# A change to a kernel

A Trainium2 kernel in raw Bass. Each change is traced through the code before it is run; then its result is given, and at the end why.

## The inputs

From the reference program:

~~~python
D_MODEL = 1024
BATCH = 1
SEQ = 128
DEPTH = 1
DEC_BATCH = 1
DEC_SEQ = 512
PAST_LEN = 256
GRID_W = 64
D_ATTN = D_MODEL // 2
HEAD_DIM = 64
N_HEADS_A = D_ATTN // HEAD_DIM
WIN_ROWS = 8
WIN_COLS = 16
D_POOL = D_MODEL // 4
POOL_WINDOWS = (2, 4, 8, 16)
POOL_GROUP_DIM = D_POOL // len(POOL_WINDOWS)
D_CONV = D_MODEL // 4
CONV_WIDTH = 31
D_MIX = D_ATTN + D_POOL + D_CONV
D_IN = 3 * D_ATTN + D_POOL + 2 * D_CONV
N_EXPERTS = 16
N_GROUPS = 4
EXPERTS_PER_GROUP = N_EXPERTS // N_GROUPS
TOP_K = 2
D_FF = 512
EPS = 1e-6
kernel_name = "hybrid_natten_pool_conformer_moe_diffusion_step"
_drawn_inputs = setup_inputs
def setup_inputs(seed: int = 0) -> dict:
    key = jax.random.key(seed)
    ks = jax.random.split(key, 32)
    def nrm(k, shape, s):
        return jax.random.normal(k, shape, jnp.float32) * s
    return {
        "x_prompt": nrm(ks[0], (BATCH, SEQ, D_MODEL), 1.0),
        "x_sample": nrm(ks[1], (DEC_BATCH, DEC_SEQ, D_MODEL), 1.0),
        "cache_k": nrm(ks[2], (DEC_BATCH, DEPTH, PAST_LEN, N_HEADS_A, HEAD_DIM), 1.0),
        "cache_v": nrm(ks[3], (DEC_BATCH, DEPTH, PAST_LEN, N_HEADS_A, HEAD_DIM), 1.0),
        "c": nrm(ks[4], (DEC_BATCH, D_MODEL), 1.0),
        "c_ctx": nrm(ks[5], (D_MODEL,), 1.0),
        "w_ada": nrm(ks[6], (DEPTH, D_MODEL, 6 * D_MODEL), 0.5 * D_MODEL ** -0.5),
        "b_ada": nrm(ks[7], (DEPTH, 6 * D_MODEL), 0.02),
        "norm1_g": 1.0 + nrm(ks[8], (DEPTH, D_MODEL), 0.1),
        "norm2_g": 1.0 + nrm(ks[9], (DEPTH, D_MODEL), 0.1),
        "w_in": nrm(ks[10], (DEPTH, D_MODEL, D_IN), D_MODEL ** -0.5),
        "w_out": nrm(ks[11], (DEPTH, D_MIX, D_MODEL), D_MIX ** -0.5),
        "rpb": nrm(ks[12], (DEPTH, N_HEADS_A, 2 * WIN_ROWS - 1, 2 * WIN_COLS - 1), 0.1),
        "pool_w": nrm(ks[13], (DEPTH, len(POOL_WINDOWS), POOL_GROUP_DIM, POOL_GROUP_DIM), POOL_GROUP_DIM ** -0.5),
        "pool_scale": 1.0 + nrm(ks[14], (DEPTH, D_POOL), 0.1),
        "conv_w": nrm(ks[15], (DEPTH, CONV_WIDTH, D_CONV), CONV_WIDTH ** -0.5),
        "conv_b": nrm(ks[16], (DEPTH, D_CONV), 0.02),
        "conv_ln_g": 1.0 + nrm(ks[17], (DEPTH, D_CONV), 0.1),
        "conv_ln_b": nrm(ks[18], (DEPTH, D_CONV), 0.02),
        "conv_pw_w": nrm(ks[19], (DEPTH, D_CONV, D_CONV), D_CONV ** -0.5),
        "conv_pw_b": nrm(ks[20], (DEPTH, D_CONV), 0.02),
        "w_router": nrm(ks[21], (D_MODEL, N_EXPERTS), D_MODEL ** -0.5),
        "b_router": nrm(ks[22], (N_EXPERTS,), 0.01),
        "moe_w_gate": nrm(ks[23], (DEPTH, N_EXPERTS, D_MODEL, D_FF), D_MODEL ** -0.5),
        "moe_w_up": nrm(ks[24], (DEPTH, N_EXPERTS, D_MODEL, D_FF), D_MODEL ** -0.5),
        "moe_w_down": nrm(ks[25], (DEPTH, N_EXPERTS, D_FF, D_MODEL), D_FF ** -0.5),
        "final_g": 1.0 + nrm(ks[26], (D_MODEL,), 0.1),
    }
def setup_inputs(seed=0):
    import zlib
    import numpy as np
    out = dict(_drawn_inputs(seed))
    spreads = {}
    factors = {'cache_k': 3.01,
     'rpb': 8.0,
     'pool_scale': 2.688,
     'conv_b': 6.061,
     'conv_ln_g': 2.879,
     'conv_ln_b': 6.258,
     'conv_pw_b': 8.0}
    for name, (base, spread) in spreads.items():
        noise = np.random.default_rng([zlib.crc32(name.encode()), seed]).standard_normal(out[name].shape)
        drawn = base * np.exp(spread * noise) if base else spread * noise
        out[name] = __import__('jax').numpy.asarray(drawn.astype(out[name].dtype))
    for name, factor in factors.items():
        out[name] = (out[name] * factor).astype(out[name].dtype)
    return out
~~~

## The kernel

This version passes the check below. Parts that the changes do not touch are left out, as marked.

~~~python
from contextlib import ExitStack
import numpy as np
import concourse.bass as bass
from concourse import mybir
from concourse.alu_op_type import AluOpType as ALU
ACT = mybir.ActivationFunctionType
F32 = mybir.dt.float32
U32 = mybir.dt.uint32
I32 = mybir.dt.int32
AX = mybir.AxisListType
P = 128
D = 1024
KD = D // P
NCTX = 128
NLAT = 512
NTOK = NLAT + NCTX
TT = NTOK // P
# ... lines 18 to 23 left out
NE, NG, EPG = 16, 4, 4
# ... lines 25 to 37 left out
EXTRA = 32
WIDE = 2
VISIT = [0, 1, 12, 2, 6, 7, 13, 3, 8, 9, 14, 4, 10, 11, 15, 5]
def held(c):
    return P if c > 96 else 96 if c > 64 else 64
def most_overflow():
    left, n = 2 * NTOK, 0
    for least in sorted(c + 1 + EXTRA * (p == WIDE) for p, c in enumerate(CAP)) + [P] * (2 * NTOK // P):
        if left < least:
            return n
        left, n = left - least, n + 1
MAXOV = most_overflow()
MAXOV += MAXOV % 2
NT = NE + MAXOV + 2
# ... lines 52 to 58 stand in the diff
CO, _o = {}, 0
for _n, _w in CW:
    CO[_n] = (_o, _o + _w)
    _o += _w
# ... lines 63 to 111 left out
def fill_plan(evacuation):
    plan = [(("vec",), "D")]
# ... lines 114 to 135 left out
    for i in range(1, TT + LAG):
        if 1 < i < TT:
            plan.append((("wo", i, 0), "D"))
        if i >= LAG:
            plan += [(("hT", i - LAG, 0), "A"), (("hT", i - LAG, 1), "A")]
        if i < TT:
            plan.append((("wo", i, 1), "D"))
        if i >= TT:
# ... lines 144 to 150 stand in the diff
STEPS = PAIRS + 3
BESIDE = {0: [("pw", 0)], 1: [("pw", 1)], 2: [("pwc",)], 3: [("ada", 9)], 4: [("adT", 9)], 15: [("modT",)],
          PAIRS + 1: [("Sc", 0), ("Sc", 1)], PAIRS + 2: [("wo", 0, 0)]}
PLAN = fill_plan(False)
TAKEN = fill_plan(True)
NTH = {key: n for n, (key, _) in enumerate(PLAN)}
# ... lines 157 to 176 left out
def build(nc, t):
    ctx = ExitStack()
    def sb(name, shape, dt=F32):
# ... lines 180 to 182 left out
    bank = [ctx.enter_context(nc.psum_tensor(f"bank{i}", [P, 512], F32)) for i in range(8)]
# ... lines 184 to 186 left out
    rb = sb("rb", [P, 16952])
    rc = sb("rc", [P, KD * NTOK])
    re = sb("re", [P, 5440])
# ... lines 190 to 193 left out
    adr = sb("adr", [P, P])
    mod = sb("mod", [P, 6, 2, KD])
# ... lines 196 to 203 left out
    wts = sb("wts", [P, 2, TT])
# ... lines 205 to 207 left out
    def K(name):
        return cst[:, CO[name][0]:CO[name][1]]
    def V(name):
        return (vecT if name in dict(VR) else cwT)[:, VO[name][0]:VO[name][0] + VO[name][1]]
    ident = K("ident")
    hT = ra[:, :].rearrange("p (k n) -> p k n", k=KD)
    bc = ra[:, 0:4096].rearrange("p (b n) -> p b n", b=4)
# ... lines 215 to 227 left out
    pts = cuts[11].rearrange("p (b n) -> p b n", b=2)
    hT0 = cuts[9].rearrange("p (k n) -> p k n", k=KD)
    ckr = cuts[10][:, 0:1024].rearrange("p (j n) -> p j n", j=2)
    odd = rb[:, 0:12288].rearrange("p (q n) -> p q n", q=3)
# ... lines 232 to 240 stand in the diff
    junk = re[:, 2048:3072]
    junk2 = ra[:, 4096:5120]
    e0, e1, e2, e3 = 2 * LC, 2 * LC + 2 * NTOK, 2 * LC + 2 * NTOK + 2 * NACC, 2 * LC + 4 * NTOK + 2 * NACC
    yc = re[:, 0:e0].rearrange("p (m n) -> p m n", m=2)
    sg = re[:, e0:e1].rearrange("p (m n) -> p m n", m=2)
    acc = re[:, e1:e2].rearrange("p (m n) -> p m n", m=2)
# ... lines 247 to 254 left out
    yo = re[:, 0:2048].rearrange("p (b n) -> p b n", b=2)
    gs = re[:, 2048:3072].rearrange("p (b n) -> p b n", b=2)
    hidT = re[:, 3072:4096].rearrange("p (b f n) -> p b f n", b=2, f=FC)
    wset = [[slots[:, s, :] for s in EVEN], [odd[:, q, :] for q in range(3)]]
    fy = slots[:, :, :].rearrange("p a b -> p (a b)")[:, 0:2 * TT * D].rearrange("p (c k n) -> p c k n", c=TT, k=2)
# ... lines 260 to 267 stand in the diff
    S = {n: sem(n) for n in """cst_in rest_in w3_in vec_in cw_in small_in poolw_in cachek_in cachev_in rpb_in rpad_out rwin_out raw_in bc_in bc2_in
        psum_full evac_a evac_d cond_zero cond_ready ssq_ready ms_ready sqrt_ready xn_ready mod_ready h_ready h0_ready
# ... lines 270 to 277 stand in the diff
    w_odd = [sem(f"w_odd{i}") for i in range(3)]
    x_in = [sem(f"x_in{i}") for i in range(TT)]
    h2_out = [sem(f"h2_out{i}") for i in range(2)]
    xg_in = [sem(f"xg_in{i}") for i in range(2)]
    y_out = [sem(f"y_out{i}") for i in range(2)]
    fy_in = [sem(f"fy_in{i}") for i in range(TT)]
    def chained(eng, name):
        n = [0]
        def link(ins):
            n[0] += 1
            ins.then_inc(S[name], 1)
            eng.wait_ge(S[name], n[0])
        return link
    def filled(eng, *key):
        eng.wait_ge(S["psum_full"], NTH[key] + 1)
        return bank[BANK[key]]
    def emptied(eng, *key):
        eng.wait_ge(S["evac_a" if WHO[key] == "A" else "evac_d"], TURN[key])
# ... lines 296 to 303 left out
    def ge(eng, s, n):
        if not (isinstance(n, int) and n <= 0):
            eng.wait_ge(S[s] if isinstance(s, str) else s, n)
# ... lines 307 to 320 left out
    def turn(i, b):
        return 2 * i + b if isinstance(i, int) else NE
    def place(n):
        return VISIT[n] if n < NE else n
# ... lines 325 to 336 left out
    def y_stored(i, b):
        if isinstance(i, int):
            return stored(b, 2 * i + b) + 16 * max(0, i - NE // 2)
        return i * 16 + (stored(b, NE) - 16 * (NE // 2))
    block = ctx.enter_context(nc.Block())
    @block.sync
    def _(sp):
        sp.dma_start(cst[:, 0:P], t["consts"][:, 0:P]).then_inc(S["cst_in"], 16)
        for n, (key, _) in enumerate(LOADS):
# ... lines 346 to 363 left out
            if kind == "ada":
                src = t["w_ada"][0].rearrange("(k p) n -> p k n", p=P)[:, :, 512 * j:512 * j + 512]
            elif kind == "in":
                src = t["w_in"][0].rearrange("(k p) n -> p k n", p=P)[:, :, 512 * j:min(512 * j + 512, 2304)]
            else:
                src = t["w_out"][0].rearrange("(k p) n -> p k n", p=P)[:, 4 * j:4 * j + 4, :]
            if n == 13:
# ... lines 371 to 374 left out
                for c in (96, 64):
                    at_q = [q for q in range(NE) if held(CAP[q]) == c]
                    rest = t["yd"][at_q[0] * P:(at_q[-1] + 1) * P, :].rearrange("(q p) n -> p q n", p=P)[c:P]
                    sp.dma_start(rest, cuts[11][0:P - c, :].unsqueeze(1).to_broadcast([P - c, len(at_q), D])).then_inc(
                        S["zeros_out"], 16)
            k, w = src.shape[1], src.shape[2]
            if key == ("in", 3):
                dst = slots[:, SLOT[n], :].rearrange("p (k n) -> p k n", k=KD)
                sp.dma_start(dst[:, 0:2], src[:, 0:2]).then_inc(S["w3_in"], 16)
                sp.dma_start(dst[:, 2:KD], src[:, 2:KD]).then_inc(w_slot[SLOT[n]], 16)
                continue
            sp.dma_start(slots[:, SLOT[n], 0:k * w].rearrange("p (k n) -> p k n", k=k), src).then_inc(w_slot[SLOT[n]], 16)
# ... lines 387 to 394 left out
        for q in range(3):
            sp.wait_ge(S["psum_full"], NTH[LOADS[NLOAD - 3 + q][1]] + 1)
            load(0, q, 0)
            if q == 0:
                emptied(sp, "aT", 4)
                load(1, 0, 1)
                for r in (1, 2):
                    src = t["w_ada"][0].rearrange("(k p) n -> p k n", p=P)[:, :, 512 * (9 + r):512 * (10 + r)]
                    sp.dma_start(odd[:, r, :].rearrange("p (k n) -> p k n", k=KD), src).then_inc(w_odd[r], 16)
        for r in (1, 2):
            sp.wait_ge(S["psum_full"], NTH["ada", 9 + r] + 1)
            if r == 2:
                for b in range(2):
# ... lines 408 to 415 stand in the diff
                if isinstance(tile, int) and tile == WTILE:
                    sp.wait_ge(S["more_y_evac"], 1)
                    for q in range(4):
                        sp.dma_start(t["yd"][MORE * P:MORE * P + EXTRA, 256 * q:256 * q + 256],
                                     yo2[32 * q:32 * q + 32, :]).then_inc(S["more_out"], 16)
                return
            row = place(tile) * P
            for h in range(2):
                sp.dma_start(t["yd"][row:row + 64, 512 * h:512 * h + 512],
                             yo[64 * h:64 * h + 64, b, 0:512]).then_inc(y_out[b], 16)
            if held(cap(tile)) == 96:
                for q in range(4):
                    sp.dma_start(t["yd"][row + 64:row + 96, 256 * q:256 * q + 256],
                                 yo[32 * q:32 * q + 32, b, 512:768]).then_inc(y_out[b], 16)
        for tile in range(NE - 2):
# ... lines 431 to 433 left out
            at_n = 1 + MAXOV + place(tile + 2) - 2
            e = sp.value_load(oi[0:1, at_n:at_n + 1], min_val=0, max_val=NE - 1)
            sp.wait_ge(S["gu_full"], tile * 4 + 2)
            load(b, 0, e)
            sp.wait_ge(S["gu_full"], tile * 4 + 4)
            load(b, 1, e)
            sp.wait_ge(S["y_full"], tile * 2 + 2)
# ... lines 441 to 443 left out
        def load_more(b, tile, n):
            at_n = slice(n + 1, n + 2) if isinstance(n, int) else bass.ds(n + 1, 1)
            e = sp.value_load(oi[0:1, at_n], min_val=0, max_val=NE - 1)
            sp.wait_ge(S["gu_full"], tile * 4 + 2)
            load(b, 0, e)
            sp.wait_ge(S["gu_full"], tile * 4 + 4)
            load(b, 1, e)
            sp.wait_ge(S["y_full"], tile * 2 + 2)
# ... lines 452 to 482 left out
    def _(act):
        link = chained(act, "act_chain")
        sc = nc.scalar
        def evac(out, in_, func=ACT.Copy, last=True, **kw):
            ins = sc.activation(out, in_, func, **kw)
            if last:
                ins.then_inc(S["evac_a"], 1)
        o = 0
        for name, rows in VR:
            src = t[name]
            if len(src.shape) == 2:
                src = src[0]
# ... lines 495 to 607 left out
        for m in range(2):
            evac(mT[:, 4 + m, NLAT:NTOK], b[:, m * P:(m + 1) * P], ACT.Identity, last=m == 1,
                 scale=V("pool_scale")[:, m:m + 1])
# ... lines 611 to 680 left out
        def xt_out(i, b):
            c = cap(turn(i, b))
            act.wait_ge(S["xt_full"], i * 4 + (2 * b + 1))
            ge(act, "gu_full", i * 8 + (4 * b - 4))
            sc.activation(xt[:, b, 0:4, 0:c], bank[0][:, :].rearrange("p (k n) -> p k n", k=4)[:, :, 0:c],
                          ACT.Copy).then_inc(S["xt_evac_a"], 1)
        def tiles(i, b):
            c = cap(turn(i, b))
            wide = turn(i, b) == WTILE
            n = c + EXTRA * wide
            ge(act, "hid_done", i * 4 + (2 * b - 2))
            for h in range(2):
                act.wait_ge(S["gu_full"], i * 8 + (4 * b + (2 if small(turn(i, b)) else h + 1)))
                if small(turn(i, b)):
                    sc.activation(gs[:, b, P * h:P * h + P], bank[2][:, P * h:P * h + P], ACT.Silu).then_inc(S["silu_done"], 1)
                    continue
                if wide:
                    sc.activation(gs2[:, 2 * h:2 * h + 2], halves(bank[2 + h], n)[:, :, P:n], ACT.Silu)
                sc.activation(halves(gs[:, b, 2 * c * h:], c), halves(bank[2 + h], n)[:, :, 0:c],
                              ACT.Silu).then_inc(S["silu_done"], 1)
            xt_out(i + b, 1 - b)
            if turn(i, b) == WTILE - 1:
# ... lines 703 to 711 stand in the diff
            if small(turn(i, b)):
                act.wait_ge(S["hidT_full"], smalls(turn(i, b)))
# ... lines 714 to 738 stand in the diff
    @block.vector
    def _(dve):
        link = chained(dve, "dve_chain")
        v = nc.vector
        def evac(out, in_):
            v.tensor_copy(out, in_).then_inc(S["evac_d"], 1)
# ... lines 745 to 753 left out
        def mean_of(i):
# ... lines 755 to 760 left out
            v.tensor_scalar(ss[:, 0, i:i + 1], ss[:, 0, i:i + 1], 1.0 / D, EPS, ALU.mult, ALU.add).then_inc(S["ms_ready"], 1)
# ... lines 762 to 827 left out
            emptied(dve, "S", 8 * tile + 7)
# ... lines 829 to 852 left out
        def add_mixed(i, hf):
# ... lines 854 to 856 left out
            cols = slice(512 * hf, 512 * hf + 512)
# ... lines 858 to 911 left out
        def beats(values, groups, out):
            w = 16 * groups
            mine = values.rearrange("p (g e) -> p g e", g=groups).unsqueeze(3).to_broadcast([P, groups, 4, 4])
# ... lines 915 to 949 left out
        ex, rk, ofs, jt, row, til, ov, tt_, sl = (q10[:, q] for q in range(9))
# ... lines 951 to 956 left out
        rank, rows = ranks[:, 0:n], ranks[:, n:]
# ... lines 958 to 963 left out
        v.tensor_tensor(firsthot, three(sel2[:, 0:n])[:, :, 0:2], K("tok").unsqueeze(2).to_broadcast([P, TT, 2]),
                        ALU.mult).then_inc(S["tiles_hot"], 1)
# ... lines 966 to 971 left out
        tab = room[:, 0:48].rearrange("p (t e) -> p t e", t=3)
# ... lines 973 to 1015 left out
        link(v.scalar_tensor_tensor(tt_, tt_, float(NE), bs, ALU.add, ALU.subtract))
        link(v.tensor_tensor(tt_, tt_, ov, ALU.mult))
        link(v.tensor_tensor(til, bs, tt_, ALU.add))
        link(v.tensor_scalar(ov, ov, -1.0, 1.0, ALU.mult, ALU.add))
        link(v.scalar_tensor_tensor(ov, rk, float(P), ov, ALU.is_ge, ALU.mult))
        link(v.scalar_tensor_tensor(row, ov, -float(P), row, ALU.mult, ALU.add))
# ... lines 1022 to 1032 stand in the diff
        tv = pa_[:, 64:64 + MAXOV * NE].rearrange("p (j e) -> p j e", j=MAXOV)
        jj = K("iota")[:, 0:MAXOV].unsqueeze(2).to_broadcast([P, MAXOV, NE])
        def row16(ap):
            return ap.unsqueeze(1).to_broadcast([P, MAXOV, NE])
# ... lines 1037 to 1048 left out
        for k in range(2):
            link(v.tensor_tensor(tmp, aff, hot[:, k], ALU.mult))
            link(v.tensor_reduce(wts[:, k, :], three(tmp), AX.X, ALU.add))
        link(v.tensor_tensor(pf[:, 1, 0:TT], wts[:, 0, :], wts[:, 1, :], ALU.add))
# ... lines 1053 to 1064 stand in the diff
            ge(dve, "gu_full", i * 8 + (4 * b - 4))
            v.tensor_copy(xt[:, b, 4:8, 0:c],
                          bank[1][:, :].rearrange("p (k n) -> p k n", k=4)[:, :, 0:c]).then_inc(S["xt_evac_d"], 1)
# ... lines 1068 to 1074 stand in the diff
        def tiles(i, b):
            c = cap(turn(i, b))
            wide = turn(i, b) == WTILE
            n = c + EXTRA * wide
            ge(dve, "y_full", i * 4 + (2 * b - 2))
            for h in range(2):
                dve.wait_ge(S["silu_done"], i * 4 + (2 * b + h + 1))
                dve.wait_ge(S["gu_full"], i * 8 + (4 * b + (4 if small(turn(i, b)) else h + 3)))
                if small(turn(i, b)):
                    cols = slice(P * h, P * h + P)
                    v.tensor_tensor(hid[:, b, cols], gs[:, b, cols], bank[3][:, cols], ALU.mult).then_inc(S["hid_done"], 1)
# ... lines 1086 to 1088 left out
                v.tensor_tensor(hidT[:, b, 2 * h:2 * h + 2, 0:c], halves(gs[:, b, 2 * c * h:], c),
                                halves(bank[6 + h], n)[:, :, 0:c], ALU.mult).then_inc(S["hid_done"], 1)
            if small(turn(i, b)):
                dve.wait_ge(S["hidT_full"], smalls(turn(i, b)))
                v.tensor_copy(hidT[:, b, 1:FC:2, 0:64],
# ... lines 1094 to 1109 stand in the diff
            v.tensor_scalar(ss[:, 0, c:c + 1], ss[:, 0, c:c + 1], 1.0 / D, EPS, ALU.mult, ALU.add).then_inc(S["ms3_ready"], 1)
        def inverse(c):
            dve.wait_ge(S["sqrt3_ready"], c + 1)
            v.reciprocal(ss[:, 2, c:c + 1], ss[:, 1, c:c + 1]).then_inc(S["rms3_ready"], 1)
        def finished(c):
# ... lines 1115 to 1138 stand in the diff
        finished(TT - 1)
    @block.gpsimd
    def _(pool):
        link = chained(pool, "pool_chain")
# ... lines 1143 to 1147 left out
        for name, rows in VR2:
            src = t[name]
            if len(src.shape) == 2:
                src = src[0]
            o = VO[name][0]
            pool.dma_start(cwrow[o:o + rows, :], src.rearrange("(a p) -> a p", p=P)).then_inc(S["cw_in"], 16)
# ... lines 1154 to 1164 left out
        g.memset(re[:, 0:e0], 0.0).then_inc(S["pads_ready"], 1)
        def modulation(vec, a=0, n=KD):
            emptied(pool, "adT", 2 * vec + (a + n) // 4 - 1)
            m = mod[:, vec, :, a:a + n]
            def both(rows):
# ... lines 1170 to 1185 left out
        flat = t["rwin"].rearrange("q h a w -> (q h a w)")
# ... lines 1187 to 1225 left out
        def row(vec, who):
            r = (2 * vec + who) * KD
            return t["modr"][r:r + KD, :].rearrange("a b -> (a b)").unsqueeze(0).to_broadcast([P, D])
# ... lines 1229 to 1241 left out
        pool.dma_start(t["modr"][0:48, :], mrow).then_inc(S["mrow_out"], 16)
        pool.wait_ge(S["mrow_out"], 16)
        for q, (vec, who) in enumerate(((0, 1), (0, 0), (2, 1), (1, 1))):
            pool.dma_start(bc[:, q, :], row(vec, who)).then_inc(S["bc_in"], 16)
        emptied(pool, "aT", 4)
        for q, vec in enumerate((2, 1)):
            pool.dma_start(bc2[:, q, :], row(vec, 0)).then_inc(S["bc2_in"], 16)
        for i in range(TT):
            if i < TT - 1:
                pool.wait_ge(S["hn_ready"], i + 1)
                g.tensor_tensor(h2[:, i % 2, :], h2[:, i % 2, :], bc[:, 3, :], ALU.add).then_inc(S["h2_ready"], 1)
                pool.wait_ge(S["h2_ready"], i + 1)
            else:
                pool.wait_ge(S["h2_last"], 1)
            pool.dma_start(t["h2d"][i * P:(i + 1) * P, :], h2[:, i % 2, :]).then_inc(h2_out[i % 2], 16)
        def gate_rows():
# ... lines 1258 to 1265 stand in the diff
            c, at_n = P, bass.ds(tile, 1)
            if isinstance(tile, int):
                c, at_n = cap(tile), slice(place(tile), place(tile) + 1)
            g.tensor_copy(gi[:, b:b + 1], ridx[:, at_n]).then_inc(S["gi_ready"], 1)
            pool.wait_ge(S["gi_ready"], tile - 1)
            pool.sem_inc(S["gi_seen"], 1)
            g.indirect_dma_start(xg[0:c, b, :], None, t["h2d"],
                                 bass.IndirectOffsetOnAxis(ap=gi[0:c, b:b + 1], axis=0)).then_inc(xg_in[b], 16)
        modulation(5)
        for b in range(2):
# ... lines 1276 to 1287 stand in the diff
        def overflow(i, b):
            tiles(i, b)
            pool.wait_ge(xg_in[b], i * 16 + 32)
# ... lines 1291 to 1295 left out
        for c in range(TT):
            for k in range(2):
                g.indirect_dma_start(fy[:, c, k, :], None, t["yd"],
                                     bass.IndirectOffsetOnAxis(ap=slot_u[:, k, c:c + 1], axis=0)).then_inc(fy_in[c], 16)
        pool.wait_ge(S["vcache_out"], 16)
    @block.tensor
    def _(pe):
        mm = nc.tensor.matmul
        def take(*key):
            if PRIOR[key] is not None:
                emptied(pe, *PRIOR[key])
            return bank[BANK[key]]
        def give(ins):
            ins.then_inc(S["psum_full"], 1)
# ... lines 1310 to 1477 left out
        def score(pair):
            tile, m = pair // 4, pair % 4
            rows = [slice(64 * u, 64 * u + 64) for u in range(2)]
# ... lines 1481 to 1537 left out
        def logits(last):
            b = take("lgT", last)
            for k in range(KD):
                for q in (k % 4,) if last else range(4):
                    tok = slice((TT - 1) * P, TT * P) if last else slice(q * P, (q + 1) * P)
# ... lines 1543 to 1583 left out
        pe.wait_ge(S["tiles_hot"], 1)
        for e in range(2):
            b = take("first", e)
            pe.wait_ge(S["rows_hot"], e + 1)
# ... lines 1588 to 1593 stand in the diff
            b = take("table")
            pe.wait_ge(S["tiles_hot"], 2)
# ... lines 1596 to 1602 stand in the diff
                pe.wait_ge(xg_in[b], i * 16 + 16)
                ge(pe, "xt_evac_a", i * 2 + b)
                ge(pe, "xt_evac_d", i * 2 + b)
            c = cap(turn(i, b))
            for q in range(4):
                ins = nc.tensor.transpose(bank[hf][:, q * P:q * P + c], xg[0:c, b, 4 * hf + q:D:KD], ident[0:c, 0:c])
            ins.then_inc(S["xt_full"], 1)
# ... lines 1610 to 1615 left out
        def gate_up(q, w, rows, n):
            parts = 1 if n >= P else 2
            m = P // parts
            for h in range(2):
# ... lines 1620 to 1625 left out
                ins.then_inc(S["gu_full"], 1)
        def gate_up_small(to, w, rows):
            for k in range(KD):
                for h in range(2):
                    ins = mm(to[64 * h:64 * h + 64, 0:256], rows[:, k, 0:64], w[:, k, 256 * h:256 * h + 256],
                             start=k == 0, stop=k == KD - 1)
                    if k == KD - 1:
                        ins.then_inc(S["gu_full"], 1)
# ... lines 1634 to 1653 left out
        def tiles(i, b):
            c = cap(turn(i, b))
            wide = turn(i, b) == WTILE
            rows = xt[:, b, :, :]
            n = c + EXTRA * wide
            w = weights(i, b, 0)
            pe.wait_ge(S["xt_evac_a"], i * 2 + (b + 1))
            pe.wait_ge(S["xt_evac_d"], i * 2 + (b + 1))
            if wide:
                pe.wait_ge(S["more_xt_evac"], 1)
            if turn(i, b) == WTILE + 1:
                pe.wait_ge(S["more_y_evac"], 1)
            if small(turn(i, b)):
                gate_up_small(bank[2], w, rows)
                gate_up_small(bank[3], weights(i, b, 1), rows)
            else:
                gate_up(2, w, rows, n)
# ... lines 1671 to 1687 stand in the diff
                    ins = nc.tensor.transpose(bank[6 + h][:, 0:P], hid[:, b, P * h:P * h + P], ident)
                ins.then_inc(S["hidT_full"], 1)
            xT(i + b, 1 - b, 1)
            if turn(i, b) == WTILE - 1:
                pe.wait_ge(S["xt_evac_a"], i * 2 + (b + 2))
                pe.wait_ge(S["more_in"], 16)
                for q in range(KD):
                    ins = nc.tensor.transpose(bank[0][:, EXTRA * q:EXTRA * q + EXTRA], xg2[:, q:D:KD],
                                              ident[0:EXTRA, 0:EXTRA])
# ... lines 1697 to 1703 stand in the diff
                pe.wait_ge(S["sel_evac_d"], 1)
            ht = hidT[:, b]
            def later():
                if small(turn(i, b)):
# ... lines 1708 to 1715 stand in the diff
                pe.wait_ge(S["hid_done"], i * 4 + (2 * b + 1))
            if held(c) == P:
                down_rows(0, wd, ht, later).then_inc(S["y_full"], 1)
                if wide:
                    down_quarters(bank[2], wd, hidT2).then_inc(S["more_y"], 1)
                down_rows(1, wd, ht, None).then_inc(S["y_full"], 1)
            elif held(c) == 96:
                down_halves(bank[4], wd, ht, 0, 512, (0, 1, 2, 3), later).then_inc(S["y_full"], 1)
                down_quarters(bank[5], wd, ht[:, :, 64:96]).then_inc(S["y_full"], 1)
# ... lines 1725 to 1748 stand in the diff
        "w_out", "rpb", "pool_w", "pool_scale", "conv_w", "conv_b", "conv_ln_g", "conv_ln_b", "conv_pw_w",
        "conv_pw_b", "w_router", "b_router", "moe_w_gate", "moe_w_up", "moe_w_down", "final_g"]
_OUTS = [("y_prompt", (1, NCTX, D)), ("y_sample", (1, NLAT, D)), ("new_k", (1, 1, NCTX, H, DH)),
         ("new_v", (1, 1, NCTX, H, DH))]
_SCRATCH = [("h2d", (NTOK, D)), ("yd", (BIG * P, D)), ("modr", (64, P)), ("rpad", (120, 48)), ("rwin", (8, H, 8, 48))]
# ... lines 1754 to 1763 left out
    for name, shape in _OUTS:
        t[name] = nc.dram_tensor(f"out_{name}", shape, F32, kind="ExternalOutput").ap()
    for name, shape in _SCRATCH:
# ... lines 1767 to 1770 left out
~~~

## The check

Each version is built for the chip and then run in the instruction-level simulator with its race detector on. The run must end, and the outputs must be finite and agree with the reference within bounds. A version can fail by a data race, a semaphore race, a deadlock, NaN or inf, wrong values, a read of memory that it has not written, or a refusal by the build. The simulator fills memory that was never written with NaN and refuses most reads of bytes that still belong to an earlier tile.

## Change 1, to the kernel above

~~~diff
--- before.py
+++ after.py
@@ -52,7 +52,7 @@
 MORE = NE + MAXOV
 BIG = MORE + 1
 WTILE = VISIT.index(WIDE)
-FIRST = 2
+FIRST = 3
 RING = 6
 CW = [("ident", P), ("tri", P), ("ones", P), ("iota", P), ("tok", TT), ("tie", 16),
       ("edge", 32), ("invw", 2), ("mask", 3 * 256), ("thr", 8), ("fold", 16), ("caps", NE - 2)]
@@ -144,7 +144,7 @@
             plan += [(("lgT", i - TT), "A"), (("lg", i - TT), "A")]
     for j in (10, 11):
         plan += [(("ada", j), "A"), (("adT", j), "A")]
-    plan += [(("rank",), "D"), (("first", 0), "D"), (("first", 1), "D"), (("table",), "D"), (("gateT",), "A")]
+    plan += [(("rank",), "D"), (("first", 0), "D"), (("first", 1), "D"), (("gateT",), "A"), (("table",), "D")]
     return plan
 LAG = 2
 PAIRS = 2 * H
@@ -232,9 +232,8 @@
     bc2 = rb[:, 12288:14336].rearrange("p (b n) -> p b n", b=2)
     h2 = rb[:, 14336:16384].rearrange("p (b n) -> p b n", b=2)
     rowhot = rb[:, 12288:12288 + 10 * P].rearrange("p (b n) -> p b n", b=10)
-    tilehot = rb[:, 13568:13568 + 10 * NT].rearrange("p (b n) -> p b n", b=10)
+    tilehot = rb[:, 15616:15616 + 20 * NT].rearrange("p (b s n) -> p b s n", b=10, s=2)
     firsthot = rb[:, 14100:14110].rearrange("p (a e) -> p a e", e=2)
-    before = rb[:, 13568 + 10 * NT:13568 + 10 * NT + (TT + 1) * NE]
     up, s1, s2 = (rc[:, i * 2 * LP:(i + 1) * 2 * LP].rearrange("p (m n) -> p m n", m=2) for i in range(3))
     mT = rc[:, :].rearrange("p (k n) -> p k n", k=KD)
     xn = re[:, 0:2048].rearrange("p (b n) -> p b n", b=2)
@@ -260,8 +259,14 @@
     xg2 = ra[0:EXTRA, 3072:4096]
     gs2, hidT2 = (ra[:, o:o + P].rearrange("p (f n) -> p f n", f=FC) for o in (4352, 4608))
     yo2 = ra[:, 4736:4992]
-    diag = rb[:, 14336:14336 + 2 * TT * P].rearrange("p (k c n) -> p k c n", k=2, c=TT)
+    g_half = rb[:, 14336:15360].rearrange("p (s n) -> p s n", s=2)
+    tabs = rb[:, 15360:15360 + 6 * NT + 2]
+    tab_row, tab_half, tab_quarter = (tabs[:, 2 * NT * q:2 * NT * q + 2 * NT].rearrange("p (s n) -> p s n", s=2)
+                                      for q in range(3))
+    tab_more = tabs[:, 6 * NT:6 * NT + 2]
     picked = rb[:, 15616:15616 + NTOK]
+    g_quarter = rb[:, 16256:16768].rearrange("p (s n) -> p s n", s=2)
+    scale = re[:, 4096:5120]
     ylast = ra[:, 3072:4096]
     pa_, pb_ = ra[:, 4096:4416], ra[:, 4416:4736]
     rw = re[:, 5120:5440]
@@ -270,8 +275,8 @@
         pads_ready rpad_ready ones_ready tap_done df_ready sq_ready sd_ready yn_ready
         act_ready bm_ready smax_done pv_done spread_ready mixed_ready o_free expc_done mrow_out kcache_out vcache_out
         ssq2_ready ms2_ready sqrt2_ready hn_ready h2_ready h2_last tiles_hot rows_hot route_ready ridx_ready oi_ready
-        xt_full xt_evac_a xt_evac_d gu_full silu_done hid_done hidT_full hidT_evac_a hidT_evac_d y_full y_evac_a y_evac_d bcend_in
-        sel_ready sel_full sel_evac_a sel_evac_d diag_ready sum_ready x2_ready ssq3_ready ms3_ready sqrt3_ready rms3_ready out_ready out_done
+        xt_full xt_evac_a xt_evac_d gu_full silu_done hid_done hidT_full hidT_evac_a hidT_evac_d y_full y_left y_right bcend_in
+        sel_ready sel_full sel_evac_a sel_evac_d tab_ready scale_ready sum_ready x2_ready ssq3_ready ms3_ready sqrt3_ready rms3_ready out_ready out_done
         more_in more_xt more_xt_evac more_y more_y_evac more_out
         zeros_ready zeros_out moe_stored over_stored gi_seen xg_seen gi_ready dve_chain pool_chain act_chain""".split()}
     w_slot = [sem(f"w_slot{i}") for i in range(3)]
@@ -408,8 +413,8 @@
                     sp.wait_ge(xg_in[b], 16)
             load(1, r, 1)
         def store(b, tile):
-            sp.wait_ge(S["y_evac_a"], tile + 1)
-            sp.wait_ge(S["y_evac_d"], tile + 1)
+            sp.wait_ge(S["y_left"], tile + 1)
+            sp.wait_ge(S["y_right"], tile + 1)
             if not isinstance(tile, int) or held(cap(tile)) == P:
                 row = place(tile) * P if isinstance(tile, int) else tile * P
                 sp.dma_start(t["yd"][bass.ds(row, P), :], yo[:, b, :]).then_inc(y_out[b], 16)
@@ -703,9 +708,6 @@
                 act.wait_ge(S["more_xt"], 1)
                 sc.activation(xt[:, 1 - b, :, P:P + EXTRA], bank[0][:, 0:256].rearrange("p (k n) -> p k n", k=KD),
                               ACT.Copy).then_inc(S["more_xt_evac"], 1)
-            if turn(i, b) == 0:
-                b_ = filled(act, "gateT")
-                evac(adr[0:16, :], b_[0:16, 0:P])
             if turn(i, b) == 1:
                 act.wait_ge(S["sel_full"], 1)
                 sc.activation(picked[:, 0:512], bank[4][:, :], ACT.Copy).then_inc(S["sel_evac_a"], 1)
@@ -714,25 +716,15 @@
                 ge(act, "y_full", i * 4 + (2 * b - 2))
                 sc.activation(hidT[:, b, 0:FC:2, 0:64], bank[6][:, 0:P].rearrange("p (f n) -> p f n", f=2),
                               ACT.Copy).then_inc(S["hidT_evac_a"], 1)
-            act.wait_ge(S["y_full"], i * 4 + (2 * b + 1))
-            ge(act, y_out[b], y_stored(i, b))
-            w = 256 if held(c) == 64 else 512
-            if turn(i, b) == NE - 1:
-                sc.activation(ylast[:, 0:512], bank[4][:, :], ACT.Copy).then_inc(S["y_evac_a"], 1)
-                act.wait_ge(S["y_full"], 2 * NE)
-                sc.activation(ylast[:, 512:D], bank[5][:, :], ACT.Copy).then_inc(S["y_evac_d"], 1)
-            else:
-                sc.activation(yo[:, b, 0:w], bank[4][:, 0:w], ACT.Copy).then_inc(S["y_evac_a"], 1)
-            if wide:
-                act.wait_ge(S["more_y"], 1)
-                sc.activation(yo2, bank[2][:, 0:256], ACT.Copy).then_inc(S["more_y_evac"], 1)
+        b = filled(act, "gateT")
+        evac(adr[0:16, :], b[0:16, 0:P])
         xt_out(0, 0)
         act.wait_ge(S["xt_full"], 2)
         sc.activation(xt[:, 0, 4:8, 0:P], bank[1][:, :].rearrange("p (k n) -> p k n", k=4), ACT.Copy).then_inc(S["xt_evac_d"], 1)
         over_tiles(act, tiles)
         sc.activation(ss[:, 1, 0:1], ss[:, 1, 0:1], ACT.Sqrt)
         for d in range(TT):
-            act.wait_ge(S["x2_ready"], d + 1)
+            act.wait_ge(S["x2_ready"], 2 * d + 2)
             sc.activation(fy[:, d, 1, :], x[:, d, :], ACT.Square, accum_out=ss[:, 0, d:d + 1]).then_inc(S["ssq3_ready"], 1)
             act.wait_ge(S["ms3_ready"], d + 1)
             sc.activation(ss[:, 1, d:d + 1], ss[:, 0, d:d + 1], ACT.Sqrt).then_inc(S["sqrt3_ready"], 1)
@@ -1022,11 +1014,13 @@
         link(v.scalar_tensor_tensor(til, ov, float(MORE - WIDE), til, ALU.mult, ALU.add))
         link(v.scalar_tensor_tensor(sl, til, float(P), row, ALU.mult, ALU.add))
         link(v.tensor_copy(slot_u[:, :, :], sl))
-        th = tilehot.rearrange("p (k c) n -> p k c n", k=2)
+        th = tilehot.rearrange("p (k c) s n -> p k c s n", k=2)[:, :, :, 1]
+        for b in range(2):
+            dve.wait_ge(h2_out[b], 16 * (3 - b))
         link(v.tensor_tensor(th, K("iota")[:, 0:NT].unsqueeze(1).unsqueeze(1).to_broadcast([P, 2, TT, NT]),
                              til.unsqueeze(3).to_broadcast([P, 2, TT, NT]), ALU.is_equal))
-        v.tensor_tensor(th, th, K("tok").unsqueeze(1).unsqueeze(3).to_broadcast([P, 2, TT, NT]),
-                        ALU.mult).then_inc(S["tiles_hot"], 1)
+        v.tensor_tensor(tilehot.rearrange("p (k c) s n -> p k c s n", k=2)[:, :, :, 0], th,
+                        K("tok").unsqueeze(1).unsqueeze(3).to_broadcast([P, 2, TT, NT]), ALU.mult)
         rows_of(row)
         names = room[:, 968:968 + 1 + MAXOV + 14]
         link(v.tensor_copy(names[:, 0:1], upto[:, 15:16]))
@@ -1053,12 +1047,11 @@
         link(v.reciprocal(pf[:, 1, 8:8 + TT], pf[:, 1, 0:TT]))
         for k in range(2):
             link(v.tensor_tensor(wts[:, k, :], wts[:, k, :], pf[:, 1, 8:8 + TT], ALU.mult))
-        for b in range(2):
-            dve.wait_ge(h2_out[b], 16 * (3 - b))
-        v.tensor_tensor(diag, ident.unsqueeze(1).unsqueeze(1).to_broadcast([P, 2, TT, P]),
-                        wts[:, :, :].unsqueeze(3).to_broadcast([P, 2, TT, P]), ALU.mult).then_inc(S["diag_ready"], 1)
+        v.tensor_tensor(th, th, wts[:, :, :].unsqueeze(3).to_broadcast([P, 2, TT, NT]), ALU.mult).then_inc(S["tiles_hot"], 1)
         b = filled(dve, "table")
         evac(ridx[:, 2:NT], b[:, 2:NT])
+        v.tensor_scalar(tab_row[:, 0], b[:, 0:NT], float(NLAT), None, ALU.is_ge)
+        v.tensor_copy(tab_row[:, 1], b[:, NT:2 * NT]).then_inc(S["tab_ready"], 1)
         def xt_out(i, b):
             c = cap(turn(i, b))
             dve.wait_ge(S["xt_full"], i * 4 + (2 * b + 2))
@@ -1068,7 +1061,6 @@
         def selection():
             mine = ov
             link(v.tensor_scalar(mine, til, float(VISIT[-1]), None, ALU.is_equal))
-            link(v.tensor_tensor(mine, mine, wts[:, :, :], ALU.mult))
             hots = rowhot.rearrange("p (k i) n -> p k i n", k=2)
             link(v.tensor_tensor(hots, hots, mine.unsqueeze(3).to_broadcast([P, 2, TT, P]), ALU.mult))
             v.tensor_tensor(hots[:, 0], hots[:, 0], hots[:, 1], ALU.add).then_inc(S["sel_ready"], 1)
@@ -1094,16 +1086,49 @@
                               bank[7][:, 0:P].rearrange("p (f n) -> p f n", f=2)).then_inc(S["hidT_evac_d"], 1)
             if turn(i, b) == 1:
                 dve.wait_ge(S["sel_full"], 1)
+                link(v.tensor_copy(tabs[:, 2 * NT:6 * NT + 2], bank[5][:, P:P + 4 * NT + 2]))
                 v.tensor_copy(picked[:, 512:NTOK], bank[5][:, 0:P]).then_inc(S["sel_evac_d"], 1)
             xt_out(i + b, 1 - b)
             if turn(i, b) == 0:
                 selection()
-            if turn(i, b) == NE - 1:
-                return
+            if turn(i, b) == 0:
+                dve.wait_ge(S["bcend_in"], 16 * 8)
+                dve.wait_ge(S["tab_ready"], 1)
+                for rows in (bc, g_half, g_quarter):
+                    link(v.tensor_tensor(rows[:, 0], rows[:, 0], rows[:, 1], ALU.subtract))
+            at_n = place(turn(i, b)) if turn(i, b) < NE else i * 2 + b
+            left, right = {P: ((tab_row, bc, 512),) * 2, 96: ((tab_half, g_half, 512), (tab_quarter, g_quarter, 256)),
+                           64: ((tab_half, g_half, 256),) * 2}[held(c)]
+            def gates(to, tab, rows, n):
+                return v.scalar_tensor_tensor(scale[:, to:to + n], rows[:, 0, 0:n], tab_at(tab, 0), rows[:, 1, 0:n],
+                                              ALU.mult, ALU.add)
+            def tab_at(tab, s):
+                return tab[:, s, bass.ds(at_n, 1)]
+            ge(dve, "y_left", i * 2 + b)
+            ge(dve, "y_right", i * 2 + b)
+            if held(c) == 96:
+                gates(0, *left)
+                gates(512, *right).then_inc(S["scale_ready"], 1)
+            else:
+                gates(0, left[0], left[1], 2 * left[2]).then_inc(S["scale_ready"], 1)
+            dve.wait_ge(S["scale_ready"], i * 2 + (b + 1))
+            out = ylast if turn(i, b) == NE - 1 else yo[:, b, :]
+            dve.wait_ge(S["y_full"], i * 4 + (2 * b + 1))
+            ge(dve, y_out[b], y_stored(i, b))
+            w = left[2]
+            v.scalar_tensor_tensor(out[:, 0:w], bank[4][:, 0:w], tab_at(left[0], 1), scale[:, 0:w],
+                                   ALU.mult, ALU.mult).then_inc(S["y_left"], 1)
+            if wide:
+                dve.wait_ge(S["y_left"], WTILE + 1)
+                link(v.scalar_tensor_tensor(scale[:, 0:256], g_quarter[:, 0, :], tab_more[:, 0:1], g_quarter[:, 1, :],
+                                            ALU.mult, ALU.add))
+                dve.wait_ge(S["more_y"], 1)
+                v.scalar_tensor_tensor(yo2, bank[2][:, 0:256], tab_more[:, 1:2], scale[:, 0:256],
+                                       ALU.mult, ALU.mult).then_inc(S["more_y_evac"], 1)
             dve.wait_ge(S["y_full"], i * 4 + (2 * b + 2))
-            ge(dve, y_out[b], y_stored(i, b))
-            a, w = {P: (512, 512), 96: (512, 256), 64: (256, 256)}[held(c)]
-            v.tensor_copy(yo[:, b, a:a + w], bank[5][:, 0:w]).then_inc(S["y_evac_d"], 1)
+            n = right[2]
+            v.scalar_tensor_tensor(out[:, w:w + n], bank[5][:, 0:n], tab_at(right[0], 1), scale[:, w:w + n],
+                                   ALU.mult, ALU.mult).then_inc(S["y_right"], 1)
         over_tiles(dve, tiles)
         def mean_square(c):
             dve.wait_ge(S["ssq3_ready"], c + 1)
@@ -1115,24 +1140,20 @@
             dve.wait_ge(S["rms3_ready"], c + 1)
             v.scalar_tensor_tensor(fy[:, c, 1, :], x[:, c, :], ss[:, 2, c:c + 1], bc[:, 2, :],
                                    ALU.mult, ALU.mult).then_inc(S["out_ready"], 1)
-        dve.wait_ge(S["bcend_in"], 16 * 3)
-        for c in range(FIRST):
-            dve.wait_ge(fy_in[c], 32)
-            link(v.tensor_scalar(fy[:, c, 1, :], fy[:, c, 1, :], wts[:, 1, c:c + 1], None, ALU.mult))
-            link(v.scalar_tensor_tensor(fy[:, c, 0, :], fy[:, c, 0, :], wts[:, 0, c:c + 1], fy[:, c, 1, :], ALU.mult, ALU.add))
-            link(v.tensor_tensor(fy[:, c, 0, :], fy[:, c, 0, :], bc[:, 0, :], ALU.mult))
-            link(v.tensor_tensor(x[:, c, :], x[:, c, :], fy[:, c, 0, :], ALU.add))
         for c in range(TT):
+            if c < FIRST:
+                dve.wait_ge(fy_in[c], 32)
+                for k in range(2):
+                    link(v.tensor_tensor(x[:, c, :], x[:, c, :], fy[:, c, k, :], ALU.add))
             if c >= 1:
                 mean_square(c - 1)
             for hf in range(2):
                 dve.wait_ge(S["sum_ready"], 2 * c + hf + 1)
                 cols = slice(512 * hf, 512 * hf + 512)
-                link(v.tensor_tensor(fy[:, c, 0, cols], bank[(2, 6, 0)[c % 3] + hf][:, :], bc[:, 0 if c < 4 else 1, cols], ALU.mult))
+                v.tensor_tensor(x[:, c, cols], x[:, c, cols], bank[(2, 6, 0)[c % 3] + hf][:, :],
+                                ALU.add).then_inc(S["x2_ready"], 1)
             if c >= 1:
                 inverse(c - 1)
-            v.tensor_tensor(x[:, c, :], x[:, c, :], fy[:, c, 0, :], ALU.add).then_inc(S["x2_ready"], 1)
-            if c >= 1:
                 finished(c - 1)
         mean_square(TT - 1)
         inverse(TT - 1)
@@ -1258,8 +1279,14 @@
             emptied(pool, "gateT")
             pool.dma_start(t["modr"][48:64, :], adr[0:16, :]).then_inc(S["mrow_out"], 16)
             pool.wait_ge(S["mrow_out"], 32)
-            for q, src in enumerate((row(3, 1), row(3, 0), t["final_g"].rearrange("(a n) -> a n", a=1).to_broadcast([P, D]))):
-                pool.dma_start(bc[:, q, :], src).then_inc(S["bcend_in"], 16)
+            both = t["modr"][48:64, :].rearrange("(s a) b -> s (a b)", s=2)
+            for to, parts in ((bc[:, 0:2, :], 1), (g_half, 2), (g_quarter, 4)):
+                m, w = P // parts, D // parts
+                for h in range(parts):
+                    pool.dma_start(to[m * h:m * h + m], both[:, w * h:w * h + w].unsqueeze(0).to_broadcast([m, 2, w])).then_inc(
+                        S["bcend_in"], 16)
+            pool.dma_start(bc[:, 2, :], t["final_g"].rearrange("(a n) -> a n", a=1).to_broadcast([P, D])).then_inc(
+                S["bcend_in"], 16)
         pool.wait_ge(h2_out[0], 16 * 3)
         pool.wait_ge(h2_out[1], 16 * 2)
         def gather(b, tile):
@@ -1276,12 +1303,11 @@
             emptied(pool, "first", b)
             g.indirect_dma_start(xg[:, b, :], None, t["h2d"],
                                  bass.IndirectOffsetOnAxis(ap=ridx[:, b:b + 1], axis=0)).then_inc(xg_in[b], 16)
+        gate_rows()
         emptied(pool, "table")
         def tiles(i, b):
             pool.wait_ge(S["xt_full"], i * 4 + (2 * b + 2))
             gather(b, i * 2 + (2 + b))
-            if turn(i, b) == 1:
-                gate_rows()
             if turn(i, b) == WTILE - 2:
                 g.indirect_dma_start(xg2, None, t["h2d"],
                                      bass.IndirectOffsetOnAxis(ap=ridx[0:EXTRA, MORE:MORE + 1], axis=0)).then_inc(S["more_in"], 16)
@@ -1588,6 +1614,9 @@
             for q in range(TT):
                 ins = mm(b[:, 0:2], rowhot[:, e * TT + q, :], firsthot[:, q, :], start=q == 0, stop=q == TT - 1)
             give(ins)
+        b = take("gateT")
+        pe.wait_ge(S["mod_ready"], 8)
+        give(nc.tensor.transpose(b[0:16, 0:P], mod[:, 5, :, :].rearrange("p s k -> p (s k)"), ident))
         keep_warm(12)
         emptied(pe, "first", 1)
         def table():
@@ -1596,7 +1625,8 @@
             for q in range(10):
                 if q % TT == 0:
                     pe.wait_ge(S["rows_hot"], q // TT + 3)
-                ins = mm(b[:, 0:NT], rowhot[:, q, :], tilehot[:, q, :], start=q == 0, stop=q == 9)
+                ins = mm(b[:, 0:2 * NT], rowhot[:, q, :], tilehot[:, q, :, :].rearrange("p s n -> p (s n)"),
+                         start=q == 0, stop=q == 9)
             give(ins)
         def xT(i, b, hf):
             if hf == 0:
@@ -1671,17 +1701,22 @@
                 gate_up(6, weights(i, b, 1), rows, n)
             if turn(i, b) == 0:
                 table()
-                b_ = take("gateT")
-                pe.wait_ge(S["mod_ready"], 8)
-                give(nc.tensor.transpose(b_[0:16, 0:P], mod[:, 5, :, :].rearrange("p s k -> p (s k)"), ident))
             xT(i + b, 1 - b, 0)
             if turn(i, b) == 1:
                 pe.wait_ge(S["sel_ready"], 1)
-                pe.wait_ge(S["y_evac_a"], 1)
-                pe.wait_ge(S["y_evac_d"], 1)
+                pe.wait_ge(S["y_left"], 1)
+                pe.wait_ge(S["y_right"], 1)
                 for q in range(4):
                     nc.tensor.transpose(bank[4][:, q * P:(q + 1) * P], rowhot[:, q, :], ident)
-                nc.tensor.transpose(bank[5][:, 0:P], rowhot[:, 4, :], ident).then_inc(S["sel_full"], 1)
+                nc.tensor.transpose(bank[5][:, 0:P], rowhot[:, 4, :], ident)
+                flat = tabs[:, 0:2 * NT]
+                for o, rows, n, vals in ((0, slice(0, 64), 2, flat), (2 * NT, slice(64, 96), 4, flat),
+                                         (4 * NT, slice(0, EXTRA), 4, flat[:, MORE:2 * NT:NT])):
+                    m = P // n
+                    for h in range(n):
+                        ins = mm(bank[5][m * h:m * h + m, P + o:P + o + vals.shape[1]], ident[:, rows], vals,
+                                 start=True, stop=True)
+                ins.then_inc(S["sel_full"], 1)
             if small(turn(i, b)):
                 for h in range(2):
                     pe.wait_ge(S["hid_done"], i * 4 + (2 * b + h + 1))
@@ -1697,7 +1732,7 @@
                 ins.then_inc(S["more_xt"], 1)
             wd = weights(i, b, 2)
             if turn(i, b) == 0:
-                emptied(pe, "table")
+                pe.wait_ge(S["tab_ready"], 1)
                 emptied(pe, "gateT")
             if turn(i, b) == 1:
                 pe.wait_ge(S["sel_evac_a"], 1)
@@ -1708,8 +1743,8 @@
                     pe.wait_ge(S["hidT_evac_d"], smalls(turn(i, b)))
                 else:
                     pe.wait_ge(S["hid_done"], i * 4 + (2 * b + 2))
-            ge(pe, "y_evac_a", i * 2 + b)
-            ge(pe, "y_evac_d", i * 2 + b)
+            ge(pe, "y_left", i * 2 + b)
+            ge(pe, "y_right", i * 2 + b)
             if small(turn(i, b)):
                 pe.wait_ge(S["hidT_evac_a"], smalls(turn(i, b)))
             else:
@@ -1725,24 +1760,26 @@
             else:
                 down_halves(bank[4], wd, ht, 0, 256, (0, 2, 1, 3), later).then_inc(S["y_full"], 1)
                 down_halves(bank[5], wd, ht, 256, 256, (0, 2, 1, 3), None).then_inc(S["y_full"], 1)
+            if turn(i, b) >= NE - 1:
+                pe.wait_ge(S["xt_evac_a"], i * 2 + (b + 2))
+                pe.wait_ge(S["xt_evac_d"], i * 2 + (b + 2))
         for hf in range(2):
             xT(0, 0, hf)
         keep_warm(4)
         over_tiles(pe, tiles)
-        pe.wait_ge(S["diag_ready"], 1)
         keep_warm(4)
         for c in range(TT):
             if c >= FIRST:
                 pe.wait_ge(fy_in[c], 32)
             if c >= 2:
-                pe.wait_ge(S["x2_ready"], max(1, c - 2))
+                pe.wait_ge(S["x2_ready"], max(2, 2 * c - 4))
             for hf in range(2):
                 cols = slice(512 * hf, 512 * hf + 512)
                 to = bank[(2, 6, 0)[c % 3] + hf]
                 for q in range(2) if c >= FIRST else ():
-                    mm(to[:, :], diag[:, q, c, :], fy[:, c, q, cols], start=q == 0, stop=False)
+                    mm(to[:, :], ident, fy[:, c, q, cols], start=q == 0, stop=False)
                 if c == 0:
-                    pe.wait_ge(S["y_evac_d" if hf else "y_evac_a"], NE)
+                    pe.wait_ge(S["y_right" if hf else "y_left"], NE)
                 mm(to[:, :], picked[:, c * P:(c + 1) * P], ylast[:, cols], start=c < FIRST, stop=True).then_inc(S["sum_ready"], 1)
     ctx.close()
 _INS = ["x_prompt", "x_sample", "cache_k", "cache_v", "c", "c_ctx", "w_ada", "b_ada", "norm1_g", "norm2_g", "w_in",
~~~

### Trace

1. The diff, in order.
 - `FIRST` 2→3; the plan swaps `gateT` before `table`.
 - `tilehot` moves to rb 15616 with two planes; `before` and `diag` go.
 - New rb views: `g_half` 14336:15360, `tabs` from 15360, `g_quarter` 16256:16768. `scale` is re 4096:5120.
 - Semaphores `y_evac_*` become `y_left`/`y_right`; `tab_ready` and `scale_ready` are new.
 - ACT loses the y evacuation; `gateT` is evacuated before the tiles; the `x2_ready` count doubles.
 - DVE builds two-plane tables, copies `tabs`, forms `scale` and writes scaled y.
 - The final combine loses its weights.
 - Pool runs `gate_rows()` earlier, with more DMAs.
 - PE moves the `gateT` transpose, adds selection matmuls into bank 5, waits in late tiles, and uses `ident` for the sums.

2. Sizes. `EXTRA`=32, NE=16, NT = 18+MAXOV. The `tilehot` width 10·NT was at 13568 with `before` ending by 14100 (`firsthot`): 13568+10·NT+96 ≤ 14100 gives NT ≤ 43. MAXOV is even. An overflow tile takes at least c+1 tokens out of 1280. The `CAP` values are left out, but each is at least about 50, so a plausible MAXOV is 10 to 14, NT 28 to 32. `tilehot` ends at 15616+20·NT; for NT=32 that is 16256, exactly the start of `g_quarter`. `tabs` is 6·NT+2: for NT=32, 194, ending at 15554, below 15616. `g_quarter` ends at 16768, inside 16952. The `picked` view 15616:16256 equals the same span, so NT ≤ 32 fits the design.

3. Does `tilehot` share bytes with `h2` (14336:16384)? Buffer 1 is 15360:16384. The waits `h2_out[b]` ≥ 48 and 32 now precede the `th` write, b=0 → 48, b=1 → 32, matching three and two stores (i=0,2,4 and 1,3). Those stores end Pool's reads of `h2`. The wait is before the write, and `h2` is written before its store. This closes.

4. Does DVE wait for h2 stores that need later DVE work? The h2 rows are produced before routing, since the router needs them; the last store follows `h2_last`, whose increment is in left-out lines. The old code waited at the same kind of place slightly later, before `diag`, and nothing in the moved span visibly feeds `h2`. No cycle shows.

5. The `th` chain. `link(v.tensor_tensor(th, ... is_equal))` is followed by the product into plane 0 with no link. The later `v.tensor_tensor(th, th, wts..., mult)` rewrites plane 1 after many links; a link waits on `dve_chain` from its own instruction. Is plane 0's completion covered? In-order DVE completion of a later `tiles_hot` increment implies earlier instructions; the kernel already relies on that elsewhere, as in ACT's `gs2` writes before `silu_done`. The plane 1 rewrite against plane 0's earlier read of `th` is write after read on one queue with drains. `wts` is last written by a link. Closed.

6. `tiles_hot` values: the first increment is at `firsthot`, the second now at the weighted `th`. PE waits 1 for `first` and 2 inside `table()`. `table()` runs in turn 0, after gate_up. Does DVE need PE first between these? `filled(dve,"table")` follows the increment. Closed.

7. Plan order. `gateT` now comes before `table`; `NTH` counts `psum_full` in PE order. PE: `first`0, `first`1, `gateT`, then `table` in turn 0. The order matches. `BANK` derives from plan logic left out, with `PRIOR`. After the transpose, `keep_warm(12)` writes some bank in left-out lines, and `emptied(pe, "first", 1)` follows. The gateT evacuation by ACT occurs before `xt_out(0,0)`, while PE's xT(0,0,·) writes banks 0 and 1. If `gateT`'s bank were 0 or 1, xT could race its evacuation. PE waits `emptied(pe,"gateT")` only at turn 0 before down. Tiles use banks 0,1 (xT), 2,3 (gate/up), 4,5 (down), 6,7. Formerly `table` and `gateT` occupied the banks allowed during turn 0, which means 4 and 5, as the wait before down shows. The swapped order would leave `gateT` in bank 4 and `table` in bank 5. Both waits before down remain, `tab_ready` and `emptied gateT`. Closed as far as the lines show.

8. `table` bank readers: `evac(ridx)`, tab_row plane 0 and plane 1, all DVE in order; `tab_ready` sits on the last. `tab_row[:,0]` = ridx ≥ 512 picks the context row; plane 1 is the weight. Matmul columns 2·NT ≤ 64. Tiles 0 and 1 have row indices in `first`, but the table also computes all NT columns, so `b[:,0:NT]` covers them. For an empty row the sum is 0, weight 0: harmless.

9. Gate rows. `both` reshapes modr 48:64 as s=2, a=8, b=128: row 48 + s·8 + k. The transpose input is "p s k -> p (s k)", so s is the outer index, each with 8 chunks. Old `row(3,1)` = (6+1)·8 = 56 went to bc[:,0] for c<4, the latent, so s=1 is latent and s=0 context. Now bc[:,0] = s=0 (context) and bc[:,1] = s=1 (latent). Then rows[:,0] -= rows[:,1], and scale = flag·(ctx−lat)+lat, where flag = token ≥ 512. NLAT=512 and latents come first (c<4). Correct.

10. Is `(a b)` of the modulation column order right? Old `row` flattened eight 128-rows identically. Halves: `both[:, w*h:w*h+w]` to partitions m·h. With parts=2 the y halves put partitions 64h at columns 512h, matching the store. Quarters use 256. `bcend_in`: 1+2+4+1 = 8 DMAs, awaited as 128. `.unsqueeze(0).to_broadcast([m,2,w])` is a legal DRAM source.

11. Overwrites by the early `gate_rows()`. `bc` 0:2 was read by `add_mixed` and `bc[:, 2]` by DVE's h2 work; those reads finished before `h2_last`. The body left out starts with `emptied(pool,"gateT")`, evacuated by ACT after its prior work, and PE's gateT follows `first`, hence after the router. `g_half` 14336:15360 is h2 buffer 0: pool waits for `h2_out[0]` ≥ 48 before. `g_quarter` 16256:16768 overlaps h2 buffer 1 (same wait) and `slots` is elsewhere. It may also be next to `tilehot`, clear. `adr` is used by the moment of `mrow_out`≥32; its earlier uses precede.

12. Cycle? Pool `gate_rows` needs ACT `gateT`; PE gives it after `first`,1 and `mod_ready` 8, which pool's `modulation(5)` supplies before. `modulation(5)` waits on `adT` evacuated. But pool's `emptied(pool,"first",b)` also precedes `gate_rows`; DVE does that. PE after gateT waits emptied `first`. No cycle. PE's `take("first")` does not need pool's modulation. ACT waits for gateT before `xt_out(0,0)`; PE xT waits gather from pool, before `gate_rows`. Closed.

13. DVE turn 0 waits `bcend_in`; Pool issues these DMAs before `tiles`, no dependence on DVE's y. `scale` re 4096:5120 versus `hidT` 3072:4096, `gs` 2048:3072, `rw` 5120: disjoint. Earlier users of re 4096 (`df`, `h2T`, `room`) are done. `rowhot` at 12288:13568 is clear.

14. `tabs` ordering in turn 1. PE reads `tabs[:,0:2NT]` after `y_left` ≥1, which follows `tab_ready`. The outputs go to bank 5, columns 128 to 128+4NT+2 ≤ 258. Block 1: n=2, m=64, two outputs at partitions 0, 64; block 2: n=4, m=32; `ident[:, rows]` has 64 or 32 columns; K=128. `slice(64,96)` picks half rows 64..95: right for quarters. Block 3 `vals = flat[:, MORE:2*NT:NT]`: columns MORE and MORE+NT, two elements, shape 2; flags and weight, rows 0..31. MORE = NT−2, legal. `start=True` clears bits only, with one matmul each; nothing accumulates.

15. DVE copies `tabs[:,2NT:6NT+2]` before any half tile? Turn 0 (VISIT 0) uses the layout of `CAP[0]`. `selection()` runs in turn 0. If turn 0's held is 64 or 96, `tab_half` would be unwritten. `sel_full` comes only in turn 1. VISIT begins 0, 1, and the first y evacuation in turn 0 precedes it; `small` tiles and the hold order suggest low indices 0..5 are the large ones (VISIT interleaves 0,1,12,2,...; `at_q` ranges are contiguous), and `WIDE`=2 stacks past P with `down_rows`, so CAP[2]>96; CAP looks descending, hence CAP[0]>96. For c = P, gates cover 1024 columns of `bc` through [P,1] scalars of `tab_row`. Closed.

16. Names read on other engines: `scale` rewritten each tile after `y_left`, `y_right` ≥ 2i+b; `scale_ready` counts 2i+b+1. Loop variable i dynamic in overflow: `at_n = i*2+b`; tile NE is i=8, b=0, `bass.ds(16,1)`. For static turns place() indexes by q, and table columns are by `til`=bs q, as ridx is. The wide branch waits `y_left` ≥ WTILE+1 before rewriting `scale[:,0:256]`; the second half then reads `scale[:,512:1024]`. `more_y` is given after the first down_rows `y_full` and before the second: no cycle. Its bank 2 read was ACT's, now DVE's; PE's next turn waits `more_y_evac`.

17. PE bank 4 in turn 1: sel evac waits precede the down matmuls. ACT reads bank 4 and DVE bank 5, separate banks. For turn NE−1, `out` is `ylast` = ra 3072:4096, overlapping `xg2`, long used. `yo` wait `y_stored` for that turn is harmless; the y_out counts it expects come from SP's stores of earlier turns, and the old ACT line had the same wait.

18. Selection. `mine` is now an unweighted mask, since ylast is already scaled. The picked sum adds via `to`. fy rows of the VISIT[-1] tile come from zeroed yd or masking, as before; formerly weights multiplied them, and now `ident` adds them. The old code also summed fy from that tile with diag weights, so those bytes had to be zero already.

19. Final loop. c=0..2: x += fy[k], then PE's picked in banks 2/3, 6/7, 0/1. c<FIRST needs no fy wait on PE. Bank reuse at c=3 waits `x2_ready` ≥ 2: both halves of c=0; c=4 → 4; c=2 → 2, where banks 0/1 need old xt reads, now closed by the added `xt_evac` waits at turn ≥ NE−1. ACT waits 2d+2 and then writes `fy[:, d, 1]` as Square; PE read it before `sum_ready`. DVE's hf adds on x are disjoint, after links. `finished(c-1)` and `inverse` ordering stays.

20. The zero-memory question: PE reads `fy` at c≥3 through fp32 matmul with ident; NaN would spread, but gathered rows are stored or zeroed ones.

21. Weighing. The riskiest accesses are the new tabs matmuls in bank 5 and the early `bc` overwrite; `y_right` ≥1 and the h2/gateT chain order them. The `BANK` assignment and `NT` size stay unprinted. No certain fault is found; a pass is the likelier forecast.

Verdict before the run: it passes the check (chance of passing: 71 in 100).

### Result

The version passed the check.

## Why change 1 passed

A near version failed with a data race:

~~~text
RaceCondition: Single-core race (core 0)
WRITE(re) without proper synchronization with prior op READ(re) which is DVE instruction #424, but this WRITE is only synchronized with DVE instructions through #423.
Prior Instruction I-2238 : DVE TensorScalarPtr wait:S[y_out0]>=16 out=[dt.float32@re_set:[[5440, 128], [1, 256]]] in=[dt.float32@bank4_set:[[512, 128], [1, 256]], dt.float32@rb_set+15468:[[16952, 128], [1, 1]], dt.float32@re_set+4096:[[5440, 128], [1, 256]]] op0=AluOpType.mult reverse0=False op1=AluOpType.mult reverse1=False apply_transpose=False is_tensor_scalar_addr=False is_scalar_tensor_tensor=True is_tensor_tensor_scan=False negate_second_output=False  update:S[y_left]++1
[cut]
~~~

From that version to this one (the hunks that bear on the fault; one other is left out):

~~~diff
--- before.py
+++ after.py
@@ -277,5 +277,5 @@
         ssq2_ready ms2_ready sqrt2_ready hn_ready h2_ready h2_last tiles_hot rows_hot route_ready ridx_ready oi_ready
         xt_full xt_evac_a xt_evac_d gu_full silu_done hid_done hidT_full hidT_evac_a hidT_evac_d y_full y_left y_right bcend_in
-        sel_ready sel_full sel_evac_a sel_evac_d tab_ready sum_ready x2_ready ssq3_ready ms3_ready sqrt3_ready rms3_ready out_ready out_done
+        sel_ready sel_full sel_evac_a sel_evac_d tab_ready scale_ready sum_ready x2_ready ssq3_ready ms3_ready sqrt3_ready rms3_ready out_ready out_done
         more_in more_xt more_xt_evac more_y more_y_evac more_out
         zeros_ready zeros_out moe_stored over_stored gi_seen xg_seen gi_ready dve_chain pool_chain act_chain""".split()}
@@ -1101,13 +1101,16 @@
                            64: ((tab_half, g_half, 256),) * 2}[held(c)]
             def gates(to, tab, rows, n):
-                link(v.scalar_tensor_tensor(scale[:, to:to + n], rows[:, 0, 0:n], tab_at(tab, 0), rows[:, 1, 0:n],
-                                            ALU.mult, ALU.add))
+                return v.scalar_tensor_tensor(scale[:, to:to + n], rows[:, 0, 0:n], tab_at(tab, 0), rows[:, 1, 0:n],
+                                              ALU.mult, ALU.add)
             def tab_at(tab, s):
                 return tab[:, s, bass.ds(at_n, 1)]
+            ge(dve, "y_left", i * 2 + b)
+            ge(dve, "y_right", i * 2 + b)
             if held(c) == 96:
                 gates(0, *left)
-                gates(512, *right)
+                gates(512, *right).then_inc(S["scale_ready"], 1)
             else:
-                gates(0, left[0], left[1], 2 * left[2])
+                gates(0, left[0], left[1], 2 * left[2]).then_inc(S["scale_ready"], 1)
+            dve.wait_ge(S["scale_ready"], i * 2 + (b + 1))
             out = ylast if turn(i, b) == NE - 1 else yo[:, b, :]
             dve.wait_ge(S["y_full"], i * 4 + (2 * b + 1))
~~~

The weakest place is the shared buffer `scale`, `re[:, 4096:5120]`, which every tile rewrites after the previous tile's y instructions read it. The near version wrote it through `link(...)` alone, with no wait for those readers.

Its message names the reader as DVE #424. The inputs are bank 4, 256 columns, `rb_set+15468` and `re_set+4096`, with wait `S[y_out0]>=16` and update `y_left`. The offset fits 15360 + 3·32 + 12: `tab_half` plane 1 at place 12, the tile of turn 2, if NT is 32. The later write was ordered only through #423. It is cut off, and is likely the `gates` write of turn 3.

Here `ge(dve, "y_left", i * 2 + b)` and the same wait on `y_right` come before `gates`, so turn 3 needs both at 3. The wait on `scale_ready` at `i * 2 + (b + 1)` then orders the new write before its reads. In the wide turn, `dve.wait_ge(S["y_left"], WTILE + 1)` guards the extra rewrite.

The deciding rule comes from the message: a DVE write after a DVE read of the same bytes needs a wait or an explicit drain. The Trainium skill (the VectorE page) says that only a held Vector instruction waits for every earlier one to finish. By its model a start in another quadrant holds an instruction, and the operands here start at partition 0, so that rule does not protect this write. The near version was not run on the chip, so the harm there is not known.

The trace in hindsight. Step 16 decided it: `scale` is "rewritten each tile after `y_left`, `y_right` ≥ 2i+b". Its opening, "Names read on other engines", is wrong for `scale`, which only DVE writes and reads in the printed lines. Step 5 is false in its reason, "write after read on one queue with drains": the near version's message refuses exactly that, and the intervening links, such as `link(v.tensor_copy(names[:, 0:1], upto[:, 15:16]))`, order the `th` rewrite. Recounted and right: `bcend_in` 8·16 = 128, bank 5 columns up to 258, `x2_ready` 2, 2, 4 for c = 2, 3, 4. Steps 7 (banks 4 and 5), 2 (NT), 15 (`CAP`) and 17 (`y_out` guards) rested on left-out lines or a guess. The message's offset fits NT = 32, and `y_out0`>=16 fits a single full store in turn 0. The pass settles the bank doubt for the simulator only.

To carry over. When a change adds one scratch buffer rewritten for each tile on a single engine, check that each rewrite follows an explicit drain or a wait that covers the last reader (for example on its semaphore, or a link on a later instruction), because a link on the rewrite itself comes too late for unlinked reads.
